# A change to a kernel

A Trainium2 kernel in Tile. Each change is traced through the code before it is run; then its result is given, and at the end why.

## The inputs

From the reference program:

~~~python
D_MODEL = 2048
BATCH = 1
SEQ = 512
DEPTH = 1
BRANCH_WIDTH = 1024
N_BRANCH = 3
A_HEADS = 8
A_KV_HEADS = 2
A_HEAD_DIM = 128
A_WIDTH = A_HEADS * A_HEAD_DIM
IDX_HEADS = 16
IDX_DIM = 64
TOPK_MAX = 256
IDX_SCALE = (IDX_DIM ** -0.5) * (IDX_HEADS ** -0.5)
A_SCALE = A_HEAD_DIM ** -0.5
B_HEADS = 8
B_Q_RANK = 512
B_KV_RANK = 256
B_NOPE = 128
B_ROPE = 64
B_QK_DIM = B_NOPE + B_ROPE
B_V = 128
B_WIDTH = B_HEADS * B_V
B_SCALE = B_QK_DIM ** -0.5
ROPE_THETA = 10000.0
N_MEM = 256
C_HEADS = 4
C_HEAD_DIM = 256
C_WIDTH = C_HEADS * C_HEAD_DIM
C_SCALE = C_HEAD_DIM ** -0.5
REL_BUCKETS = 32
REL_MAX_DIST = 128
Q_BLOCK = 128
EPS = 1e-6
IN_SIZES = (
    A_WIDTH,
    A_KV_HEADS * A_HEAD_DIM,
    A_KV_HEADS * A_HEAD_DIM,
    A_WIDTH,
    IDX_HEADS * IDX_DIM,
    IDX_DIM,
    IDX_HEADS,
    B_Q_RANK,
    B_KV_RANK,
    B_ROPE,
    B_WIDTH,
    C_WIDTH,
    C_WIDTH,
    N_BRANCH * D_MODEL,
)
IN_WIDTH = int(sum(IN_SIZES))
_drawn_inputs = setup_inputs
def setup_inputs(seed: int = 0) -> dict:
    key = jax.random.key(seed)
    ks = jax.random.split(key, 24)
    f32 = jnp.float32
    def nrm(k, shape, fan_in):
        return jax.random.normal(k, shape, f32) * (fan_in ** -0.5)
    def gain(k, shape):
        return 1.0 + 0.02 * jax.random.normal(k, shape, f32)
    x = jax.random.normal(ks[0], (BATCH, SEQ, D_MODEL), f32)
    mem = jax.random.normal(ks[1], (BATCH, N_MEM, D_MODEL), f32)
    positions = jnp.broadcast_to(jnp.arange(SEQ, dtype=jnp.int32)[None, :], (BATCH, SEQ))
    rel_bias = 0.5 * jax.random.normal(ks[2], (REL_BUCKETS, A_HEADS), f32)
    return {
        "x": x,
        "mem": mem,
        "positions": positions,
        "rel_bias": rel_bias,
        "norm_g": gain(ks[3], (DEPTH, D_MODEL)),
        "mem_norm_g": gain(ks[4], (DEPTH, D_MODEL)),
        "w_in": nrm(ks[5], (DEPTH, D_MODEL, IN_WIDTH), D_MODEL),
        "a_q_norm_g": gain(ks[6], (DEPTH, A_HEAD_DIM)),
        "a_k_norm_g": gain(ks[7], (DEPTH, A_HEAD_DIM)),
        "b_q_lat_norm_g": gain(ks[8], (DEPTH, B_Q_RANK)),
        "b_kv_lat_norm_g": gain(ks[9], (DEPTH, B_KV_RANK)),
        "w_b_uq": nrm(ks[10], (DEPTH, B_Q_RANK, B_HEADS * B_QK_DIM), B_Q_RANK),
        "w_b_ukv": nrm(ks[11], (DEPTH, B_KV_RANK, B_HEADS * (B_NOPE + B_V)), B_KV_RANK),
        "b_q_norm_g": gain(ks[12], (DEPTH, B_QK_DIM)),
        "b_k_norm_g": gain(ks[13], (DEPTH, B_QK_DIM)),
        "w_mem_kv": nrm(ks[14], (DEPTH, D_MODEL, 2 * C_WIDTH), D_MODEL),
        "c_q_norm_g": gain(ks[15], (DEPTH, C_HEAD_DIM)),
        "c_k_norm_g": gain(ks[16], (DEPTH, C_HEAD_DIM)),
        "w_branch": nrm(ks[17], (DEPTH, N_BRANCH, BRANCH_WIDTH, D_MODEL), BRANCH_WIDTH),
        "w_out": nrm(ks[18], (DEPTH, D_MODEL, D_MODEL), D_MODEL),
    }
def setup_inputs(seed=0):
    import zlib
    import numpy as np
    out = dict(_drawn_inputs(seed))
    spreads = {}
    factors = {'norm_g': 8.0,
     'mem_norm_g': 8.0,
     'a_q_norm_g': 8.0,
     'a_k_norm_g': 8.0,
     'b_q_lat_norm_g': 8.0,
     'b_kv_lat_norm_g': 8.0,
     'b_q_norm_g': 8.0,
     'b_k_norm_g': 8.0,
     'c_q_norm_g': 8.0,
     'c_k_norm_g': 8.0}
    for name, (base, spread) in spreads.items():
        noise = np.random.default_rng([zlib.crc32(name.encode()), seed]).standard_normal(out[name].shape)
        drawn = base * np.exp(spread * noise) if base else spread * noise
        out[name] = __import__('jax').numpy.asarray(drawn.astype(out[name].dtype))
    for name, factor in factors.items():
        out[name] = (out[name] * factor).astype(out[name].dtype)
    return out
~~~

## The kernel

This version passes the check below. Parts that the changes do not touch are left out, as marked.

~~~python
import math
from contextlib import ExitStack, contextmanager
import numpy as np
import concourse.bass as bass
import concourse.tile as tile
from concourse import mybir
from concourse._compat import with_exitstack
F32 = mybir.dt.float32
F32R = mybir.dt.float32r
BF = mybir.dt.bfloat16
I32 = mybir.dt.int32
AF = mybir.ActivationFunctionType
OP = mybir.AluOpType
# ... lines 14 to 16 left out
P = 128
T = 512
NT = T // P
D = 2048
KT = D // P
# ... lines 22 to 26 left out
AQ, AK, AV, AZ, IQ, IK, IW = 0, 1024, 1280, 1536, 2560, 3584, 3648
BCQ, BCKV, BKPE, BZ = 3664, 4176, 4432, 4496
CQ, CZ, GA = 5520, 6544, 7568
# ... lines 30 to 55 left out
class Plan:
# ... lines 57 to 62 left out
    def cost(self, kind, name, out, aps, accum):
# ... lines 64 to 72 left out
        src = 1
        for x in aps[1:2]:
            src = 1
# ... lines 76 to 118 left out
    def done(name, book, but=None):
        return max((t for k, t in book.get(name, {}).items() if k != but), default=0.0)
    def ready(self, waits, slack, slack_pe):
        t = max([x.next_free() if isinstance(x, Ring) else self.done(x.tensor.name, self.wrote)
                 for x in waits if x is not PE], default=0.0)
        return t + (slack_pe if any(x is PE or isinstance(x, Ring) for x in waits) else slack)
class Slots:
    def __init__(self, plan, pool, line=0):
        self.plan, self.pool, self.past, self.line = plan, pool, {}, line
# ... lines 128 to 132 left out
    def tile(self, shape, dt, name, tag=None, bufs=1):
        tag = tag or name
        new = tag not in self.past
        t = self.pool.tile(shape, dt, name=name, tag=tag, bufs=bufs)
        if new and self.line:
            size = math.prod(shape[1:]) * (2 if dt == BF else 4)
            rest = -((size + 31) // 32 * 32 * bufs) % self.line
            if rest:
                self.pool.tile([P, rest // 4], F32, name="pad_" + tag, tag="pad_" + tag, bufs=1)
        self.plan.read[t.tensor.name] = {"slot": self.free(tag, bufs)}
        self.past.setdefault(tag, []).append(t.tensor.name)
        return t
# ... lines 145 to 147 left out
        self.name, self.n, self.hold, self.held = name, n, hold, set()
# ... lines 149 to 174 left out
        self.gpsimd = Engine(plan, nc.gpsimd, "pool")
        self.sync = Engine(plan, nc.sync, "sync")
    def __getattr__(self, name):
        return getattr(self._nc, name)
# ... lines 179 to 185 stand in the diff
        self.ctx, self.tc, self.nc, self.A, self.out = ctx, tc, Core(tc.nc, self.plan), A, out
    @contextmanager
    def slots(self, name, line=LINE, **k):
        with self.tc.tile_pool(name=name, bufs=1, **k) as p:
            yield Slots(self.plan, p, 0 if "space" in k else line)
    def rsqrt(self, pool, y, v, n):
# ... lines 192 to 196 left out
        for _ in range(3):
# ... lines 198 to 200 left out
    def split(self, hi, lo, src, gain=None):
        nc = self.nc
        if gain is None:
            nc.scalar.activation(hi, src, AF.Copy)
            nc.vector.tensor_tensor(lo, src, hi, op=OP.subtract)
        else:
            nc.scalar.activation(hi, src, AF.Copy, scale=gain)
            nc.vector.scalar_tensor_tensor(lo, src, gain, hi, op0=OP.mult, op1=OP.subtract)
    def chunk(self, w, nk, cols, act, mode, nb, evac, need=None):
        self.chunks.append(dict(w=w if isinstance(w, list) else [w], nk=nk, cols=cols, act=act, mode=mode,
                                nb=nb, evac=evac, need=need))
    def strassen(self, w, kp, ops, sinks, need, **more):
        self.chunks.append(dict(w=w, kp=kp, ops=ops, sinks=sinks, need=need, **more))
    def jobs_of(self, ci, c):
        if "kp" in c:
            return self.strassen_jobs(ci, c)
        jobs = []
        for k in range(0, c["nk"], 2):
            jobs.append(dict(c=c, k=k, raws=[(w, k * P) for w in [c["w"]]], first=k == 0,
                             last=k + 2 >= c["nk"], cols=c["cols"]))
        return jobs
    def strassen_jobs(self, ci, c):
        w, kp = c["w"], c["kp"]
        quarter = lambda i, j, kb: ([w[j]], (i * kp + 2 * kb) * P)
        jobs, sh = [], {}
        nkb = kp // 2
        if isinstance(w, dict):
# ... lines 228 to 230 left out
            return [dict(c=c, kb=kb, p=p, sh=sh, first=kb == 0 and p in ("P1", "P5", "P6", "P7"),
                         last=kb == nkb - 1, raws=[w[p](kb)], cols=512) for p, kb in order]
        for kb in range(nkb):
            g = {}
            for p in ("P1", "P5", "P6", "P7"):
                jobs.append(dict(c=c, kb=kb, p=p, g=g, sh=sh, first=kb == 0, last=kb == nkb - 1, raws=[],
                                 cols=512))
            jobs[-4]["raws"] = [quarter(0, 0, kb), quarter(0, 1, kb), quarter(1, 1, kb)]
        for kb in range(nkb):
            g = {}
            for p in ("P2", "P4", "P3"):
                jobs.append(dict(c=c, kb=kb, p=p, g=g, sh=sh, first=False, last=kb == nkb - 1, raws=[],
                                 cols=512))
            jobs[-3]["raws"] = [quarter(1, 0, kb), quarter(1, 1, kb)]
        return jobs
    def stream(self):
        nc = self.nc
        mm = nc.tensor.matmul
        tt = nc.vector.tensor_tensor
# ... lines 250 to 265 stand in the diff
                    nstr += 1
                else:
                    tag = "wraw"
                tags.setdefault(tag, []).append(len(loads))
# ... lines 270 to 278 stand in the diff
                mine = tags[l["tag"]]
                if l["place"] >= size[l["tag"]] and not loads[mine[l["place"] - size[l["tag"]]]]["done"]:
                    return
                if l["strassen"] and "strassen pool" not in self.flags:
                    return
                pool = self.wp if l["tag"] == "wraw" else self.gp if l["tag"] == "sraw" else self.bp
                r = pool.tile([P, 2, 512], F32, name=l["tag"], tag=l["tag"], bufs=size[l["tag"]])
                if isinstance(l["src"], tuple):
                    pieces, row = l["src"]
                    c0 = 0
                    for w in pieces:
                        c1 = c0 + w.shape[1]
                        nc.sync.dma_start(r[:, :, c0:c1], w[row:row + 2 * P, :].rearrange("(k p) c -> p k c", p=P))
                        c0 = c1
                else:
                    nc.sync.dma_start(r, l["src"]())
                raw[st["nload"]] = r
                st["nload"] += 1
                most -= 1
        def done(*ids):
            for i in ids:
# ... lines 300 to 319 stand in the diff
            if p == "P1":
                g["ids"] = jb["lids"]
                g["11"], g["12"], g["22"] = [raw[i] for i in jb["lids"]]
                if kb == 0:
                    sh["T2"] = self.gp.tile([P, c["kp"], 512], F32, name="T2", tag="t2")
                halves(jb, g["11"], 512)
                tt(g["11"], g["12"], g["11"], op=OP.subtract)
            elif p == "P5":
                tt(sh["T2"][:, 2 * kb:2 * kb + 2], g["22"], g["11"], op=OP.subtract)
                halves(jb, g["11"], 512)
                done(g["ids"][0])
            elif p == "P6":
                tt(g["12"], g["22"], g["12"], op=OP.subtract)
                done(g["ids"][2])
                halves(jb, sh["T2"][:, 2 * kb:2 * kb + 2], 512)
            elif p == "P7":
                halves(jb, g["12"], 512)
                done(g["ids"][1])
            elif p == "P2":
                g["ids"] = jb["lids"]
                g["21"], g["22"] = [raw[i] for i in jb["lids"]]
                t2 = sh["T2"][:, 2 * kb:2 * kb + 2]
                tt(t2, g["21"], t2, op=OP.subtract)
                halves(jb, g["21"], 512)
                done(g["ids"][0])
            elif p == "P4":
                halves(jb, sh["T2"][:, 2 * kb:2 * kb + 2], 512)
            else:
                halves(jb, g["22"], 512)
                done(g["ids"][1])
        def prep_upto(n):
            while st["nprep"] < min(n, len(jobs)):
# ... lines 352 to 359 stand in the diff
        for f in self.first_loads:
            f()
            load_some(1)
        yield "boot"
        def wait(need):
            return need and need not in self.flags
# ... lines 366 to 375 stand in the diff
            while wait(need) or jb["first"] and wait(c.get("start")):
                yield "stall"
            wh, wl = jb["hl"]
            if strassen:
                sets, kb, p = jb["sh"], jb["kb"], jb["p"]
                if jb["first"]:
                    if c.get("pre") and p == "P1":
                        c["pre"]()
                    ring = (self.pg, self.pn)[(self.turn + (p in ("P6", "P7"))) % 2]
                    sets[p] = [ring.bank([P, 512]) for _ in range(2)]
                    if p == "P7":
                        self.turn += 1
                banks = sets[dict(P2="P1", P4="P7", P3="P5").get(p, p)]
# ... lines 389 to 444 left out
    def defer(self, f, last, gap=1):
        self.kept += [f] + [lambda: None] * (gap - 1)
        if last:
            self.later, self.kept = self.later + self.kept, []
    def run(self, main, threads):
        live = [dict(gen=g, wait=()) for g in threads]
# ... lines 451 to 493 left out
        nc, A = self.nc, self.A
# ... lines 495 to 511 left out
    def small_loads(self):
        nc, A, cp = self.nc, self.A, self.cp
        self.cst = cp.tile([P, 33], F32, name="cst")
        nc.gpsimd.dma_start(self.cst, A["consts"])
        def col(name, src, n):
# ... lines 517 to 533 left out
        nc, A, cp = self.nc, self.A, self.cp
# ... lines 535 to 617 left out
    def x_thread(self, pool):
        nc = self.nc
        src = self.A["x"][0]
# ... lines 621 to 652 left out
        self.sp[key] = t
        return t
    def stage(self):
        return self.wp.tile([P, 2, 512], F32, name="stage", tag="ev", bufs=4)
    def to_dram(self, key, nb, cols, scale=None, sums=()):
        nc = self.nc
        dt = self.spill_tile(key, nb, cols)
        box = {}
        def evac(b, p):
            if b % 2 == 0:
                box["st"] = self.stage()
            st = box["st"]
            src, dst = p[:, :cols], st[:, b % 2, :cols]
            sc = 1.0 if scale is None else scale()[:, b:b + 1]
            if b % 2 == 0:
                nc.scalar.activation(dst, src, AF.Copy, scale=sc)
            else:
                if scale is None:
                    nc.vector.tensor_copy(dst, src)
                else:
                    nc.vector.tensor_scalar(dst, src, sc, None, op0=OP.mult)
                nc.gpsimd.dma_start(dt[:, b - 1:b + 1], st[:, :, :cols])
            if b == nb - 1:
                self.flags.add(key)
            def squares():
                for c0, c1, d in sums:
                    junk = self.wp.tile([P, 512], BF, name="junk", tag="junk")
                    nc.scalar.activation(junk[:, :c1 - c0], st[:, b % 2, c0:c1], AF.Square, accum_out=d(b))
                if b == nb - 1:
                    self.flags.add(key + " sums")
            if sums:
                self.defer(squares, b == nb - 1)
        return evac
    def silu_to_dram(self, key):
        nc = self.nc
        dt = self.spill_tile(key, 4, 512)
        box = {}
        def evac(b, p):
            if b % 2 == 0:
                box["st"] = self.stage()
            st = box["st"][:, b % 2]
            nc.scalar.activation(st, p, AF.Tanh, scale=0.5)
            nc.vector.scalar_tensor_tensor(st, st, 1.0, p, op0=OP.add, op1=OP.mult)
# ... lines 696 to 736 stand in the diff
        for i, (key, n, gain, (hi, lo)) in enumerate((("bcq", 512, self.g_bl, self.cqT),
                                                      ("bckv", 256, self.g_bk, self.ckT))):
            yield key + " sums"
            raw = self.lp.tile([P, NT, 512], F32, name="lraw", tag="lraw", bufs=1)
            nc.gpsimd.dma_start(raw[:, :, :n], self.sp[key][:, :, :n])
# ... lines 742 to 744 left out
            yield [raw, ss]
            nc.vector.tensor_scalar(v, ss, 1.0 / n, EPS, op0=OP.mult, op1=OP.add)
            self.rsqrt(self.lp, rs, v, NT)
            nc.vector.tensor_tensor(raw[:, :, :n], raw[:, :, :n], bc(rs, [P, NT, n], 2), op=OP.mult)
            for k in range(n // P):
                yield [raw, self.pb]
                pt = self.pb.bank([P, 512])
                for t in range(NT):
                    nc.tensor.transpose(pt[:, t * P:(t + 1) * P], raw[:, t, k * P:(k + 1) * P], self.ident)
# ... lines 754 to 756 left out
    def kpe_thread(self):
# ... lines 758 to 760 left out
        raw = pool.tile([P, NT, 64], F32, name="kpe_raw")
        nc.gpsimd.dma_start(raw, self.sp["bckv"][:, :, 256:320])
        self.kpe = self.pers.tile([P, NT, 64], F32, name="kpe")
# ... lines 764 to 772 left out
        tt(x, src, bc(g, [P, NT, 64], 1), op=OP.mult)
# ... lines 774 to 781 left out
        st = pool.tile([P, 4], F32, name=tag + "st", tag=tag + "st", bufs=2)
# ... lines 783 to 785 left out
        nc.scalar.activation(pr, ps, AF.Exp, bias=st[:, 1:2], scale=scale, accum_out=st[:, 2:3])
# ... lines 787 to 789 left out
    def c_thread(self):
        nc = self.nc
        yield "gates"
        with self.slots("cpool", side="right") as pool:
            def load(h):
                c, j = divmod(h, 2)
                sl = slice(j * 256, (j + 1) * 256)
                q = pool.tile([P, NT, 256], F32, name="c_q", tag="c_q")
                k = pool.tile([P, 2, 256], F32, name="c_k", tag="c_k")
                v = pool.tile([P, 2, 256], F32, name="c_v", tag="c_v")
                nc.gpsimd.dma_start(q, self.sp["cq%d" % c][:, :, sl])
                nc.gpsimd.dma_start(k, self.sp["ck%d" % c][:, :, sl])
                nc.gpsimd.dma_start(v, self.sp["cv%d" % c][:, :, sl])
                return q, k, v
# ... lines 804 to 848 left out
    def c_part(self, t2):
        nc = self.nc
        for h in range(4):
# ... lines 852 to 854 left out
            def til(shape, dt, name):
                return pool.tile(shape, dt, name="c%d_%s" % (t2, name), tag="c%d_%s" % (t2, name))
            pr = til([P, 2, 256], F32, "pr")
# ... lines 858 to 870 left out
            for i in range(2):
                t = 2 * t2 + i
                yield from self.softmax(pool, pr[:, i], pg[:, i], rs[:, t:t + 1], "c%d_" % t2)
            yield [pr, ring]
            pt = ring.bank([P, 2, 2, P])
            for m in range(2):
                for i in range(2):
                    nc.tensor.transpose(pt[:, m, i], pr[:, i, m * P:(m + 1) * P], self.ident)
            yield [pt]
            self.split(ph, pl, pt)
            yield [ph, pl, vh, vl, ring]
            po = ring.bank([P, 2, 256])
            for d in range(2):
                ds_ = slice(d * P, (d + 1) * P)
                n = 0
                for m in range(2):
                    for a, b in ((vh, ph), (vh, pl), (vl, ph)):
                        nc.tensor.matmul(po[:, d], a[:, m, ds_], b[:, m].rearrange("p a b -> p (a b)"),
# ... lines 889 to 898 stand in the diff
        yield "ukv3"
        yield "kpe"
        yield "latents done"
        with self.slots("bpool") as pool:
            self.flags.add("bpool")
            def load(h):
                c, j = divmod(h, 2)
                q = pool.tile([P, NT, 192], F32, name="b_q", tag="b_q")
                kv = pool.tile([P, NT, 256], F32, name="b_kv", tag="b_kv")
                nc.gpsimd.dma_start(q, self.sp["uq%d" % c][:, :, j * 192:(j + 1) * 192])
                nc.gpsimd.dma_start(kv, self.sp["ukv%d" % c][:, :, j * 256:(j + 1) * 256])
                return q, kv
            q, kv = load(0)
            yield "ukv3 sums"
# ... lines 913 to 920 left out
            for h in range(8):
# ... lines 922 to 948 left out
                self.split(qh, ql, p1, self.g_bqn)
# ... lines 950 to 952 left out
                nc.scalar.activation(qs[:64], p2[:64], AF.Copy)
                for o in (64, 0):
                    nc.scalar.activation(rh[o:o + 64], p2[64:], AF.Copy)
                nc.vector.tensor_tensor(qs[64:], p2[:64], qs[:64], op=OP.subtract)
                for o in (64, 0):
                    nc.vector.tensor_tensor(rl[o:o + 64], p2[64:], rh[64:], op=OP.subtract)
                yield [p3]
                self.split(kh, kl, p3, self.g_bkn)
# ... lines 961 to 968 stand in the diff
                yield "B part %d" % tp
            yield "idx"
        self.flags.add("B")
    def b_part(self, tp):
        nc = self.nc
        for h in range(8):
            yield "b%d" % h
            pool, rs, vh, vl, qh, ql, kh, kl, qs, rh, rl = self.b_now
            ring = self.pbs[tp]
            nblk = 2 * tp + 2
            def til(shape, dt, name, bufs=1):
                return pool.tile(shape, dt, name="b%d_%s" % (tp, name), tag="b%d_%s" % (tp, name), bufs=bufs)
            ph = til([P, nblk, 2, P], F32R, "ph")
            pl = til([P, nblk, 2, P], F32R, "pl")
            for i in range(2):
                t = 2 * tp + i
                S = (t + 1) * P
                ts = slice(t * P, S)
                yield [kh, kl, qh, ql, qs, rh, rl, ring]
                pg = ring.bank([P, 512])
                for n, (a, b) in enumerate(((qh, kh), (qh, kl), (ql, kh), (qs, rh), (qs, rl))):
# ... lines 990 to 996 stand in the diff
                for b in range(t + 1):
                    nc.tensor.transpose(pt[:, b], pr[:, b * P:(b + 1) * P], self.ident)
                yield [pt]
                self.split(ph[:, :t + 1, i], pl[:, :t + 1, i], pt[:, :t + 1])
            yield [ph, pl, vh, vl, ring]
            po = ring.bank([P, 2, P])
            for b in range(nblk):
                i0 = 0 if b < nblk - 1 else 1
                for n, (x, y) in enumerate(((vh, ph), (vh, pl), (vl, ph))):
                    nc.tensor.matmul(po[:, i0:], x[:, b], y[:, b, i0:],
# ... lines 1007 to 1016 stand in the diff
        yield "C"
        yield "iq1"
        yield "bpool"
        with self.slots("ipool") as pool:
            ikw = pool.tile([P, NT, 80], F32, name="ikw")
            nc.gpsimd.dma_start(ikw, self.sp["bckv"][:, :, 320:400])
            def load(hp):
                c, j = divmod(hp, 4)
                q = pool.tile([P, 512], F32, name="i_q", tag="i_q", bufs=2)
                nc.gpsimd.dma_start(q, self.sp["iq%d" % c][:, j])
                return q
            q = load(0)
# ... lines 1029 to 1043 left out
            def finish(pd, t, h):
                S = (t + 1) * P
# ... lines 1046 to 1052 left out
            for hp in range(8):
                yield [q]
                s0 = pool.tile([P, 512], F32R, name="i_s0", tag="i_s0", bufs=2)
# ... lines 1056 to 1062 left out
                for t in range(1, NT):
                    for a, st in ((0, s0), (1, s1)):
                        S = (t + 1) * P
# ... lines 1066 to 1079 left out
            for t in range(1, NT):
                S = (t + 1) * P
                nc.vector.tensor_tensor(sc[t][:, t * P:], sc[t][:, t * P:], self.mlow, op=OP.add)
                wk = pool.tile([P, 512], F32, name="i_wk", tag="i_wk")
                for r in range(TOPK // 8):
                    src = sc[t] if r == 0 else wk[:, :S]
# ... lines 1086 to 1108 left out
        nc, A, pool = self.nc, self.A, self.ap
# ... lines 1110 to 1165 left out
    def a_bias(self, t, bm):
        nc, pool = self.nc, self.ap
        S = (t + 1) * P
# ... lines 1169 to 1174 left out
        st = compare(*steps[0])
        for x, (b, jq) in enumerate(steps):
# ... lines 1177 to 1190 left out
            part = [[pb[:, :, i, 4 * g:4 * g + 4].rearrange("p g h s -> p h s g") for i in range(2)]
# ... lines 1192 to 1196 left out
    def a_heads(self, t, g):
# ... lines 1198 to 1200 left out
        S = (t + 1) * P
        vs = slice(g * P, (g + 1) * P)
        def til(shape, dt, name, bufs=1):
            return pool.tile(shape, dt, name="a%d_%s" % (g, name), tag="a%d_%s" % (g, name), bufs=bufs)
        def load(j):
            q = til([P, 2, P], F32, "q", 2)
            nc.gpsimd.dma_start(q, self.sp["aq%d" % g][:, t, j * 256:(j + 1) * 256])
            return q
        q = load(0)
        for j in range(2):
# ... lines 1211 to 1233 left out
            pr = self.bm[t][g][:, 2 * j:2 * j + 2]
# ... lines 1235 to 1247 left out
            halves = []
            for b0 in range(0, t + 1, 2):
# ... lines 1250 to 1252 left out
                yield [pr, ring]
                pt = ring.bank([P, 2, 2, P])
                for b in range(nb):
                    for i in range(2):
                        nc.tensor.transpose(pt[:, b, i], pr[:, i, (b0 + b) * P:(b0 + b + 1) * P],
# ... lines 1258 to 1260 left out
                self.split(ph[:, :nb], pl[:, :nb], pt[:, :nb])
                halves += [(ph, pl, b0 + b, b) for b in range(nb)]
            yield [ph, pl, ring]
            po = ring.bank([P, 2, P])
            for ph, pl, b, i in halves:
                for n, (x, y) in enumerate(((vh, ph), (vh, pl), (vl, ph))):
                    nc.tensor.matmul(po, x[:, b, vs], y[:, i], start=(b == 0 and n == 0),
                                     stop=(b == t and n == 2))
            yield [po]
# ... lines 1270 to 1276 stand in the diff
        self.swap_rings()
        with self.slots("apool") as self.ap:
            self.bm = {}
            yield from self.a_prepare()
            self.flags.add("a ready")
            for t in range(NT):
# ... lines 1283 to 1285 left out
                self.bm[t] = [self.ap.tile([P, 4, (512, 384)[t % 2 == 0]], F32, name="bm", tag="bm%d" % (t % 2), bufs=2) for _ in range(2)]
                yield from self.a_bias(t, self.bm[t])
# ... lines 1288 to 1336 left out
    def strassen_chunk(self, w, to, final=None, done=None, tail=False):
        nc = self.nc
        tt = nc.vector.tensor_tensor
        box = {}
# ... lines 1341 to 1347 left out
        def sinks(p, t, sets):
# ... lines 1349 to 1352 left out
            elif p == "P6":
                if t == 0:
                    box["u2"] = self.gp.tile([P, 2, 512], F32, name="u2", tag="ev2", bufs=2)
# ... lines 1356 to 1387 left out
    def gate_chunk(self, n, c, tail):
        g = self.sp["g%d" % n]
        col = GA + n * D + c * 1024
        win = self.A["w_in"][0]
# ... lines 1392 to 1395 left out
    def rows_chunk(self, keys, cols, sums):
        nc = self.nc
        for key in keys:
            self.spill_tile(key, NT, 512)
        left = {key: NT for key in keys}
        def done(st, i, j):
            for t in range(2):
                def squares(t=t):
                    for c0, c1, d in sums[j]:
                        junk = self.wp.tile([P, 512], BF, name="junk", tag="junk")
                        nc.scalar.activation(junk[:, :c1 - c0], st[:, t, c0:c1], AF.Square, accum_out=d(2 * i + t))
                    left[keys[j]] -= 1
                    if not left[keys[j]]:
                        self.flags.add(keys[j])
                        self.flags.add(keys[j] + " sums")
                self.defer(squares, True, 1)
        win = self.A["w_in"][0]
        self.strassen_chunk([win[:, c:c + 512] for c in cols],
                            lambda i, j: self.sp[keys[j]][:, 2 * i:2 * i + 2], None, done)
# ... lines 1415 to 1417 left out
    def t_thread(self):
# ... lines 1419 to 1421 left out
        for c in range(2):
            b = {(i, j): self.w_out_half(i, c, j) for i in range(2) for j in range(2)}
            sums = {n: self.dp.tile([P, 2, 4, 512], F32, name="w" + n) for n in ("T1", "T2", "T3", "T4")}
# ... lines 1425 to 1427 left out
            for n in ("T1", "T3", "T2", "T4"):
                for q in range(2):
                    nc.gpsimd.dma_start(sums[n][:, q], start[n][q])
                    yield
                    yield
            for x, adds in enumerate(([("T1", b[0, 1]), ("T3", b[1, 1])],
                                      [("T2", [sums["T1"][:, q] for q in range(2)])],
                                      [("T4", [sums["T2"][:, q] for q in range(2)])])):
                yield "strassen %d" % (first + 4 * c + 1 + x)
                for n, src in adds:
                    for q in range(2):
                        nc.gpsimd.dma_start(sums[n][:, q], src[q], accum_op=OP.add)
                        yield
                        yield
        self.flags.add("w sums")
    def u_place(self, k, name):
        return self.hp[0].tile([P, 4, T], F32R, name=name, tag="h%s%d" % ("hl"[k % 2], k // 2))
    def u_tile(self, k):
        return self.u_place(k, "u").rearrange("p (x k) t -> p x k t", x=2)
# ... lines 1447 to 1484 stand in the diff
            for x in range(2):
                if pair and n in "EO":
                    op = self.u_place(2 * "EO".index(n) + x, "m" + n)
                else:
                    op = self.tp.tile([P, 4, 256 if n == "A1" else 512], F32R, name="m%s%d%d" % (n, pair, x))
                self.m_ops[pair, n].append(op)
        return self.m_ops[pair, n]
    def branch_chunk(self, i, n, c):
        nc = self.nc
        box = {}
        cs = slice(c * 512, (c + 1) * 512)
        def get(key, tag, h, bufs):
            g = self.bp.tile([P, 2, 512], F32, name=tag, tag=tag, bufs=bufs)
            nc.gpsimd.dma_start(g, self.sp[key][:, 2 * h:2 * h + 2, cs])
            return g
        def act(k):
            if c == 3 and k and k % 2 == 0:
                self.flags.add("u%d out %d" % (n, k // 2 - 1))
            if k == 4:
                box["g"] = [get("g%d" % n, "yg", h, 2) for h in range(2)]
                if i:
                    box["m"] = [get("m%d" % (i - 1), "ym", h, 2) for h in range(2)]
            u = self.u[n][k // 2]
            return u[:, 0, k % 2], u[:, 1, k % 2]
        def evac(b, p):
            if i == 2 and b == 0:
                assert c < 2 or "m0 3" in self.flags
                box["sum"] = self.m_sum[c] = self.tp.tile([P, NT, 512], F32, name="m", bufs=2)
            whole = box["g"][b // 2]
            g = whole[:, b % 2]
            nc.vector.scalar_tensor_tensor(g, g, 1.0, p, op0=OP.add, op1=OP.mult)
            if i == 2:
# ... lines 1517 to 1524 stand in the diff
                if i:
                    nc.vector.tensor_tensor(g, box["m"][b // 2][:, b % 2], g, op=OP.add)
                if b % 2:
                    nc.gpsimd.dma_start(self.sp["m%d" % i][:, b - 1:b + 1, cs], whole)
            self.defer(rest, b == 3, 1)
        def post():
# ... lines 1531 to 1534 left out
            pair, odd = divmod(c, 2)
# ... lines 1536 to 1542 left out
            def halves(d):
                pt = box[d]
                nc.scalar.activation(taken(d)[1], pt.rearrange("p (t x) -> p t x", t=NT), AF.Copy, scale=0.5)
                hi, lo = self.m_op(pair, "A2" if odd else "A1")
                src = pt if odd else pt[:, :256]
                nc.scalar.activation(hi[:, d], src, AF.Copy, scale=0.5)
                nc.vector.scalar_tensor_tensor(lo[:, d], src, 0.5, hi[:, d], op0=OP.mult, op1=OP.subtract)
                if not odd:
                    self.flags.add("m%d A1 %d" % (pair, d))
                elif d == 3:
                    self.flags.add("m%d turned" % pair)
            def sums(d):
# ... lines 1555 to 1582 left out
    def out_chunk(self, c):
        nc = self.nc
        tt = nc.vector.tensor_tensor
        box = {}
# ... lines 1587 to 1589 left out
        def load(i):
            box[i] = self.tp.tile([P, 2, 1024], F32, name="x_r", tag="m", bufs=2)
            nc.gpsimd.dma_start(box[i], x[:, 2 * i:2 * i + 2, cs])
# ... lines 1593 to 1595 left out
        def sinks(p, t, sets):
# ... lines 1597 to 1601 left out
            elif p == "P6":
                if t == 0:
                    box["u2"], box["u3"] = [self.bp.tile([P, 2, 512], F32, name="u%d" % i, tag="ym", bufs=2)
                                            for i in (2, 3)]
                tt(box["u2"][:, t], box["p1"][:, t], sets["P6"][t], op=OP.subtract)
            elif p == "P7":
                u2, u3 = box["u2"][:, t], box["u3"][:, t]
# ... lines 1609 to 1625 left out
        def raw(i, j):
            return lambda kb: lambda: self.w_out_half(i, c, j)[kb // 2][:, kb % 2 * 2:kb % 2 * 2 + 2]
        def ready(n):
# ... lines 1629 to 1639 left out
        def pre():
            self.turn = 1 - c
            if c:
                load(1)
                load(0)
# ... lines 1645 to 1648 left out
    def build(self):
        ctx, tc, A = self.ctx, self.tc, self.A
        self.flags, self.sp, self.chunks, self.later, self.kept = set(), {}, [], [], []
# ... lines 1652 to 1654 left out
        self.wp = pool("wp")
# ... lines 1656 to 1660 left out
        self.dp = pool("dp", space=DRAM)
        self.pg = Ring(self.plan, ctx.enter_context(tc.tile_pool(name="pg", bufs=4, space=PSUM)), "pg", 4)
# ... lines 1663 to 1691 left out
        def close_h():
            hpool2.close()
            self.bp = bpool.enter_context(self.slots("bp", side="right", reuse_waits="tile"))
# ... lines 1695 to 1704 left out
        self.a_ss = self.cp.tile([P, NT, 10], F32, name="a_ss")
# ... lines 1706 to 1708 left out
        self.h = [[self.hp[q // 2].tile([P, 4, T], F32R, name="h%s%d" % (x, q)) for x in "hl"] for q in range(4)]
        self.act_h = lambda k: tuple(x[:, k % 4] for x in self.h[k // 4])
        win = A["w_in"][0]
        spool = ExitStack()
        sp = spool.enter_context(self.slots("spool"))
        lpool = ExitStack()
        memh = sp.tile([P, KT, NM], F32R, name="memh")
        meml = sp.tile([P, KT, NM], F32R, name="meml")
        def pre(f):
            self.chunks[-1]["pre"] = f
        def one(x, b):
            return x[:, b:b + 1]
        wm = A["w_mem_kv"][0]
        for c in range(4):
            key = ("ck0", "ck1", "cv0", "cv1")[c]
            sums = [(j * 256, j * 256 + 256, lambda b, h=2 * c + j: one(self.c_ss[:, h], 4 + b))
                    for j in range(2 if c < 2 else 0)]
            self.chunk(wm[:, c * 512:(c + 1) * 512], KT, 512, lambda k: (memh[:, k], meml[:, k]), "tm", 2,
                       self.to_dram(key, 2, 512, lambda: self.mem_rs, sums), lambda k: "mem%d" % (k + 1))
        def iq_chunk(c):
            self.chunk(win[:, IQ + c * 512:IQ + (c + 1) * 512], KT, 512, self.act_h, "fm", 4,
                       self.to_dram("iq%d" % c, 4, 512), lambda k: "x%d" % (k + 1))
        iq_chunk(0)
        pre(lambda: self.flags.add("iq0 begun"))
        self.chunk([win[:, BCKV:BCKV + 320], win[:, IK:IK + 80]], KT, 400, self.act_h, "tm", 4, self.to_dram(
            "bckv", 4, 400, sums=[(0, 256, lambda b: one(self.l_ss[:, 1], b)),
                                  (256, 320, lambda b: one(self.l_ss[:, 2], b))]), "strassen pool")
        self.chunks[-1]["ring"] = lambda: self.pn
        self.rows_chunk(["cq0", "cq1"], [CQ, CQ + 512], [
            [(h * 256, h * 256 + 256, lambda b, h=2 * c + h: one(self.c_ss[:, h], b)) for h in range(2)]
            for c in range(2)])
# ... lines 1740 to 1745 stand in the diff
            for c in range(2):
                self.gate_chunk(n, c, n == 0 and c == 1)
        iq_chunk(1)
        pre(close_gates)
        wu = A["w_b_uq"][0]
        for c in range(4):
            sums = [(j * 192, j * 192 + 192, lambda b, h=2 * c + j: one(self.b_ss[:, h], b)) for j in range(2)]
            self.chunk(wu[:, c * 384:(c + 1) * 384], 4, 384,
                       lambda k: (self.cqT[0][:, k], self.cqT[1][:, k]), "tm", 4,
                       self.to_dram("uq%d" % c, 4, 384, sums=sums), "bcqT")
        wk = A["w_b_ukv"][0]
        for c in range(4):
            sums = [(j * 256, j * 256 + P, lambda b, h=2 * c + j: one(self.b_ss[:, h], 4 + b)) for j in range(2)]
# ... lines 1759 to 1787 stand in the diff
        self.g_m = self.cp.tile([P, KT], F32, name="g_m")
        g_rows = self.cp.tile([KT, P], F32, name="g_rows")
        self.mem_in = [sp.tile([P, 2, 512], F32, name="px", tag="px", bufs=8) for _ in range(4)]
        src = A["mem"][0].rearrange("(t p) d -> p t d", p=P)
        load = self.nc.sync.dma_start
        def mem_load(a, b):
            q = a // 512
            load(self.mem_in[q][:, :, a - q * 512:b - q * 512], src[:, :, a:b])
# ... lines 1796 to 1798 left out
        def gains():
            pt = self.pb.bank([P, KT])
            self.nc.tensor.transpose(pt, g_rows, self.ident[:KT, :KT])
            self.nc.scalar.activation(self.g_m, pt, AF.Copy)
# ... lines 1803 to 1818 left out
def kernel(**inputs):
# ... lines 1820 to 1824 left out
    A = {name: nc.dram_tensor(name, a.shape, mybir.dt.from_np(a.dtype), kind="ExternalInput").ap()
# ... lines 1826 to 1831 left out
~~~

## The check

Each version is built for the chip and then run in the instruction-level simulator with its race detector on. The run must end, and the outputs must be finite and agree with the reference within bounds. A version can fail by a data race, a semaphore race, a deadlock, NaN or inf, wrong values, a read of memory that it has not written, or a refusal by the build. The simulator fills memory that was never written with NaN and refuses most reads of bytes that still belong to an earlier tile. Tile gives a tile its slot at its first write; tiles of one tag take their slots in the order in which the code first writes them, while other ready work may be reordered; a deadlock over slots is found when the kernel is built. The race detector takes semaphore waits and drains, with what follows from them, as order. Queue order serves between TensorE's matmuls and transposes, except in the row-tile case below; on another engine it does not order a compute instruction's write after an earlier compute instruction's read, whatever the distance. It also counts as data races, when nothing orders them, two engines on one PSUM bank and 32-partition quadrant, reads included; two matmuls from different row tiles of one tiling mode into one bank and quadrant; and two Pool instructions in which different Q7 cores both read or both write the same 16 partitions, the cores being counted from each operand's start partition. A wait on an engine's compute instruction covers its earlier compute instructions. Most reads of SBUF or PSUM bytes last written under another tensor's name are refused, padding included.

## Change 1, to the kernel above

~~~diff
--- before.py
+++ after.py
@@ -179,7 +179,7 @@
 def bc(ap, shape, axis):
     return ap.unsqueeze(axis).to_broadcast(shape)
 class Kern:
-    LOOK = 2
+    LOOK = 3
     NRAW = 3
     def __init__(self, ctx, tc, A, out):
         self.plan = Plan()
@@ -250,16 +250,15 @@
         jobs = []
         for ci, c in enumerate(self.chunks):
             jobs += self.jobs_of(ci, c)
-        for ji, jb in enumerate(x for x in jobs if "kp" in x["c"]):
-            jb["extra"] = ji % 4 == 3
-            jb["ready"] = isinstance(jb["c"]["w"], dict)
+        for jb in jobs:
+            jb["ready"] = "kp" in jb["c"] and isinstance(jb["c"]["w"], dict)
         loads, tags = [], {}
         nstr = 0
         for ji, jb in enumerate(jobs):
             jb["lids"] = []
             for r in jb["raws"]:
                 if jb.get("ready"):
-                    tag = "wraw" if nstr % 7 < 3 else "so"
+                    tag = "wraw" if nstr % 5 < 3 else "so"
                     nstr += 1
                 elif "kp" in jb["c"]:
                     tag = "wraw" if nstr % 6 < 3 else "sraw"
@@ -270,9 +269,9 @@
                 jb["lids"].append(len(loads))
                 loads.append(dict(src=r, tag=tag, place=len(tags[tag]) - 1, done=False,
                                   strassen="kp" in jb["c"] and not jb["ready"]))
-        size = dict(wraw=self.NRAW, sraw=3, so=4)
+        size = dict(wraw=self.NRAW, sraw=3, so=2)
         raw = {}
-        st = dict(nload=0, nprep=0)
+        st = dict(nload=0, nprep=0, adds=[])
         def load_some(most):
             while st["nload"] < len(loads) and most > 0:
                 l = loads[st["nload"]]
@@ -300,20 +299,31 @@
                 loads[i]["done"] = True
                 raw.pop(i)
             load_some(99)
+        def new_pair():
+            return [self.wp.tile([P, 2, 512], F32R, name=n, tag=n, bufs=4) for n in ("whi", "wlo")]
+        def halves_by_dma(jb, src):
+            h, l = new_pair()
+            nc.scalar.activation(h, src, AF.Copy)
+            nc.scalar.activation(l, h, AF.Copy, scale=-1.0)
+            jb["hl"] = (h, l)
+            (w,), row = jb["raws"][0]
+            st["adds"].append((st["nprep"], lambda: nc.gpsimd.dma_start(
+                l, w[row:row + 2 * P, :].rearrange("(k p) c -> p k c", p=P), accum_op=OP.add)))
+        def add_upto(n):
+            while st["adds"] and st["adds"][0][0] <= n:
+                st["adds"].pop(0)[1]()
         def halves(jb, src, w):
-            if jb.get("extra") and jb["ready"]:
-                h, l = [self.bp.tile([P, 2, 512], F32R, name=n, tag="yg", bufs=2) for n in ("whi", "wlo")]
-            else:
-                pool, bufs = (self.gp, 1) if jb.get("extra") else (self.wp, 3)
-                h = pool.tile([P, 2, 512], F32R, name="whi", tag="whi", bufs=bufs)
-                l = pool.tile([P, 2, 512], F32R, name="wlo", tag="wlo", bufs=bufs)
+            h, l = new_pair()
             self.split(h[:, :, :w], l[:, :, :w], src)
             jb["hl"] = (h, l)
         def prep(jb):
             c, w = jb["c"], jb["cols"]
             if "kp" not in c or jb["ready"]:
                 i, = jb["lids"]
-                halves(jb, raw[i][:, :, :w], w)
+                if c.get("dma"):
+                    halves_by_dma(jb, raw[i])
+                else:
+                    halves(jb, raw[i][:, :, :w], w)
                 done(i)
                 return
             g, sh, p, kb = jb["g"], jb["sh"], jb["p"], jb["kb"]
@@ -352,8 +362,6 @@
                 jb = jobs[st["nprep"]]
                 if "kp" in jb["c"] and not jb["ready"] and "hops" not in self.flags:
                     return
-                if jb.get("extra") and jb["ready"] and "m sums" not in self.flags:
-                    return
                 load_some(99)
                 prep(jb)
                 st["nprep"] += 1
@@ -366,10 +374,11 @@
         for ji, jb in enumerate(jobs):
             c = jb["c"]
             strassen = "kp" in c
-            prep_upto(ji + 1 + min(self.LOOK + strassen, ji))
+            prep_upto(ji + 1 + min(self.LOOK, ji))
             while st["nprep"] <= ji:
                 yield "stall"
                 prep_upto(ji + 1)
+            add_upto(ji + self.LOOK - 1)
             need = c["need"]
             if callable(need):
                 need = need(jb["p"], jb["kb"]) if strassen else need(jb["k"])
@@ -696,41 +705,6 @@
             if b % 2:
                 nc.gpsimd.dma_start(dt[:, b - 1:b + 1], box["st"])
         return evac
-    def gated_chunk(self, n, c):
-        nc = self.nc
-        dt = self.sp["u%d%d" % (n, c)] = self.dp.tile([P, 2, 4, 512], F32, name="sp_u")
-        key = "ABC"[n]
-        box = {}
-        new = lambda name: self.wp.tile([P, 2, 512], F32, name=name, tag="ev", bufs=4)
-        def act(k):
-            if k == 8 and n == 1 and c == 1:
-                self.flags.add("z half")
-            if k == 8:
-                box["o"] = [new("zo") for _ in range(2)]
-                for h, o in enumerate(box["o"]):
-                    nc.gpsimd.dma_start(o, self.sp["o%s%d" % (key, c)][:, 2 * h:2 * h + 2])
-            return self.act_h(k)
-        def evac(b, p):
-            if b % 2 == 0:
-                box["s"] = new("zs")
-            st, o = box["s"], box["o"][b // 2]
-            s = st[:, b % 2]
-            nc.scalar.activation(s, p, AF.Tanh, scale=0.5)
-            nc.vector.scalar_tensor_tensor(s, s, 1.0, p, op0=OP.add, op1=OP.mult)
-            if b % 2 == 0:
-                return
-            def gated():
-                nc.vector.scalar_tensor_tensor(st, st, 0.5, o, op0=OP.mult, op1=OP.mult)
-            def halves():
-                h, l = o.bitcast(F32R), st.bitcast(F32R)
-                self.split(h, l, st)
-                nc.gpsimd.dma_start(dt[:, 0, b - 1:b + 1], o)
-                nc.gpsimd.dma_start(dt[:, 1, b - 1:b + 1], st)
-            self.defer(gated, False, 2)
-            self.defer(halves, b == 3, 1)
-        col = (AZ, BZ, CZ)[n] + c * 512
-        self.chunk(self.A["w_in"][0, :, col:col + 512], KT, 512, act, "fm", 4, evac,
-                   lambda k: (key if n != 1 or c else "B heads") if k == 8 else None)
     def latent_thread(self):
         nc = self.nc
         yield "gates"
@@ -889,10 +863,10 @@
                                          start=(n == 0), stop=(n == 5))
                         n += 1
             yield [po]
-            o = til([P, 2, 256], F32, "o")
+            o = pr
             nc.scalar.activation(o, po, AF.Copy)
             self.flags.add("C%d %d" % (t2, h))
-            nc.gpsimd.dma_start(self.sp["oC%d" % c][:, 2 * j:2 * j + 2, t2 * 256:(t2 + 1) * 256], o)
+            nc.scalar.dma_start(self.sp["oC%d" % c][:, 2 * j:2 * j + 2, t2 * 256:(t2 + 1) * 256], o)
         self.flags.add("C part %d" % t2)
     def b_thread(self):
         nc = self.nc
@@ -961,8 +935,6 @@
                 self.split(vh, vl, kv[:, :, P:])
                 if h < 7:
                     q, kv = load(h + 1)
-                if h == 4:
-                    self.flags.add("B heads")
                 self.b_now = (pool, rs, vh, vl, qh, ql, kh, kl, qs, rh, rl)
                 self.flags.add("b%d" % h)
             for tp in range(2):
@@ -990,7 +962,7 @@
                     nc.tensor.matmul(pg[:, :S], a[:, ts], b[:, :S], start=(n == 0), stop=False)
                 nc.tensor.matmul(pg[:, ts], self.identb, self.mnegb, start=False, stop=True)
                 yield [pg]
-                pr = til([P, nblk * P], F32, "pr", 1 + tp)
+                pr = til([P, nblk * P], F32, "pr")
                 yield from self.softmax(pool, pr[:, :S], pg[:, :S], rs[:, t:t + 1], "b%d_" % tp)
                 yield [pr, ring]
                 pt = ring.bank([P, NT, P])
@@ -1007,10 +979,10 @@
                                      start=(b == 0 and n == 0), stop=(b == nblk - 1 and n == 2),
                                      skip_group_check=True)
             yield [po]
-            o = til([P, 256], F32, "o")
+            o = pr[:, :256]
             nc.scalar.activation(o, po.rearrange("p a b -> p (a b)"), AF.Copy)
             self.flags.add("B%d %d" % (tp, h))
-            nc.gpsimd.dma_start(self.sp["oB%d" % (h // 4)][:, h % 4, tp * 256:(tp + 1) * 256], o)
+            nc.scalar.dma_start(self.sp["oB%d" % (h // 4)][:, h % 4, tp * 256:(tp + 1) * 256], o)
         self.flags.add("B part %d" % tp)
     def idx_thread(self):
         nc = self.nc
@@ -1270,7 +1242,7 @@
             ring.release(po)
             o = til([P, 2, P], F32, "o")
             nc.scalar.activation(o, po, AF.Copy)
-            nc.gpsimd.dma_start(self.sp["oA%d" % g][:, 2 * j:2 * j + 2, t * P:(t + 1) * P], o)
+            nc.scalar.dma_start(self.sp["oA%d" % g][:, 2 * j:2 * j + 2, t * P:(t + 1) * P], o)
     def a_bias_thread(self):
         yield "B"
         yield "aq1"
@@ -1447,38 +1419,37 @@
     def u_thread(self):
         nc = self.nc
         self.u = {}
-        yield "z half"
-        for n in (2, 1):
+        for n in (2, 1, 0):
             self.u[n] = []
+            last = None
+            if n == 2:
+                yield "z half"
             for k in range(4):
-                if n == 1:
-                    yield "u2 out %d" % k
-                u = self.u_tile(k)
-                self.u[n].append(u)
+                s, o = self.stage(), self.stage()
                 c, b = divmod(2 * k, 4)
-                (nc.sync if n == 2 else nc.gpsimd).dma_start(u.bitcast(F32), self.sp["u%d%d" % (n, c)][:, :, b:b + 2])
-                self.flags.add("u%d%d" % (n, k))
-        yield "A"
-        def load(k):
-            s, o = [self.bp.tile([P, 2, 512], F32, name="u_" + x, tag="so", bufs=4) for x in "so"]
-            c, b = divmod(2 * k, 4)
-            nc.gpsimd.dma_start(s, self.sp["s0%d" % c][:, b:b + 2])
-            nc.gpsimd.dma_start(o, self.sp["oA%d" % c][:, b:b + 2])
-            return s, o
-        ahead = [load(0), load(1)]
-        self.u[0] = []
-        for k in range(4):
-            s, o = ahead.pop(0)
-            yield [s, o]
-            nc.vector.scalar_tensor_tensor(s, s, 0.5, o, op0=OP.mult, op1=OP.mult)
-            yield "u1 out %d" % k
-            u = self.u_tile(k)
-            self.u[0].append(u)
-            yield [s]
-            self.split(u[:, 0], u[:, 1], s)
-            if k < 2:
-                ahead.append(load(k + 2))
-            self.flags.add("u0%d" % k)
+                nc.sync.dma_start(s, self.sp["s%d%d" % (n, c)][:, b:b + 2])
+                if k == 0:
+                    for x in (("C",), ("B part 0", "B part 1"), ("A",))[2 - n]:
+                        yield x
+                nc.sync.dma_start(o, self.sp["o%s%d" % ("ABC"[n], c)][:, b:b + 2])
+                if last:
+                    yield from self.gate(n, k - 1, *last)
+                last = s, o
+                if n == 2:
+                    yield from self.gate(n, k, *last)
+                    last = None
+            if last:
+                yield from self.gate(n, 3, *last)
+    def gate(self, n, k, s, o):
+        yield [s, o]
+        self.nc.vector.scalar_tensor_tensor(o, s, 0.5, o, op0=OP.mult, op1=OP.mult)
+        if n < 2:
+            yield "u%d out %d" % (n + 1, k)
+        u = self.u_tile(k)
+        yield [o]
+        self.split(u[:, 0], u[:, 1], o)
+        self.u[n].append(u)
+        self.flags.add("u%d%d" % (n, k))
     def m_op(self, pair, n):
         if (pair, n) not in self.m_ops:
             self.m_ops[pair, n] = []
@@ -1517,8 +1488,6 @@
                 m = box["sum"][:, b]
                 def add():
                     nc.vector.tensor_tensor(m, box["m"][b // 2][:, b % 2], g, op=OP.add)
-                    if b == 3 and c == 3:
-                        self.flags.add("m sums")
                 self.defer(add, b == 3, 1)
                 return
             def rest():
@@ -1740,6 +1709,8 @@
         self.rows_chunk(["bcq", "akv"], [BCQ, AK], [
             [(0, 512, lambda b: one(self.l_ss[:, 0], b))],
             [(g * P, g * P + P, lambda b, g=g: one(self.a_ss[:, b], 8 + g)) for g in range(2)]])
+        self.rows_chunk(["aq0", "aq1"], [AQ, AQ + 512], [
+            [(j * P, j * P + P, lambda b, h=4 * c + j: one(self.a_ss[:, b], h)) for j in range(4)] for c in range(2)])
         for n in range(3):
             self.spill_tile("g%d" % n, NT, D)
         for n in (2, 1, 0):
@@ -1759,29 +1730,27 @@
             self.chunk(wk[:, c * 512:(c + 1) * 512], 2, 512,
                        lambda k: (self.ckT[0][:, k], self.ckT[1][:, k]), "tm", 4,
                        self.to_dram("ukv%d" % c, 4, 512, sums=sums), "bckvT")
-        for c in range(2):
-            sums = [(j * P, j * P + P, lambda b, h=4 * c + j: one(self.a_ss[:, b], h)) for j in range(4)]
-            self.chunk(win[:, AQ + c * 512:AQ + (c + 1) * 512], KT, 512, self.act_h, "tm", 4,
-                       self.to_dram("aq%d" % c, 4, 512, sums=sums))
-            if c == 0:
-                self.chunks[-1]["start"] = "kpe"
-                pre(lambda: (lpool.close(), self.flags.add("latents done")))
         for key in "ABC":
             for c in range(2):
                 self.spill_tile("o%s%d" % (key, c), 4, 512)
-        for c in range(2):
-            self.gated_chunk(2, c)
-        for c in range(2):
-            col = AZ + c * 512
-            self.chunk(win[:, col:col + 512], KT, 512, self.act_h, "fm", 4, self.silu_to_dram("s0%d" % c))
-        for c in range(2):
-            self.gated_chunk(1, c)
+        for n in (2, 0, 1):
+            for c in range(2):
+                col = (AZ, BZ, CZ)[n] + c * 512
+                act = self.act_h
+                if n == 1 and c == 1:
+                    act = lambda k: (k == 8 and self.flags.add("z half"), self.act_h(k))[1]
+                self.chunk(win[:, col:col + 512], KT, 512, act, "fm", 4, self.silu_to_dram("s%d%d" % (n, c)))
+                self.chunks[-1]["dma"] = True
+                if n == 2 and c == 0:
+                    self.chunks[-1]["start"] = "kpe"
+                    pre(lambda: (lpool.close(), self.flags.add("latents done")))
         self.chunks[-1]["post"] = close_h
         for i in range(2):
             self.spill_tile("m%d" % i, NT, D)
         for i, n in enumerate((2, 1, 0)):
             for c in range(4):
                 self.branch_chunk(i, n, c)
+                self.chunks[-1]["dma"] = i < 2
         self.m_ops, self.m_sum = {}, {}
         for c in range(2):
             self.out_chunk(c)
~~~

### Trace

1. The hunks, in order.
 - `LOOK` goes 2 to 3.
 - In `stream`, `extra` goes, `ready` is set on all jobs, the ready tags go from `nstr % 7` to `nstr % 5`, `so` drops 4 to 2, and `adds` is new.
 - `new_pair` takes `whi`/`wlo` from `wp` with 4 slots; `halves_by_dma` and `add_upto` are new.
 - The `m sums` gate and the `+ strassen` lookahead go.
 - `gated_chunk` goes.
 - `c_part` and `b_part` write their result into `pr` and store from the scalar queue; `B heads` goes; B's `pr` has one slot.
 - `a_heads` stores from the scalar queue.
 - `u_thread` is rewritten with `gate`, on `ev` tiles.
 - The `m sums` flag goes.
 - `build`: `aq0`/`aq1` become a `rows_chunk`, six silu chunks replace the gated ones, and `dma` is set on some chunks.

2. Prep depth against slots. At job ji, `prep_upto(ji + 1 + min(self.LOOK, ji))` prepares through ji+3. Trips: ji=0 prepares 0; ji=1 prepares through 2; ji=2 through 4; ji=3 through 6; then one more each trip. At ji=10, job 13 takes the pair of job 9, whose matmuls the loop has already emitted. Live pairs are 10 to 13, four of four. No pair waits on a matmul that comes later in the code.

3. Is every accumulate emitted before its matmul? `st["adds"].append((st["nprep"], ...` runs inside `prep`, before `st["nprep"] += 1`, so the stored number is the job's own index. `add_upto(ji + self.LOOK - 1)` issues indices up to ji+2 and stands after the loop that guarantees `nprep > ji`. Job 13 is prepared at 10 and added at 11; a job prepared late at ji is added in the same trip. The list is in index order, so `st["adds"][0][0] <= n` skips nothing.

4. Values of `halves_by_dma`. `h` is src rounded to F32R, `l` is `-h` exactly, then `l += w`, so `l = w - h`, the same remainder as `split`. The raw tile was loaded from `w[row:row + 2 * P, :].rearrange("(k p) c -> p k c", p=P)`, the same expression. `(w,), row` unpacks because `chunk` wraps a lone w in a list; the printed flagged chunks (silu) are one 512-column slice each. The branch chunk call is left out, so its width is not printed.

5. Is the operand legal? Source is F32 DRAM, destination an F32R SBUF tile, issued from gpsimd. The Trainium skill's DMA page makes both accumulation and a cast, a float32r destination included, SWDGE-only, and gpsimd is that path. It does not speak of the two in one DMA; nothing printed forbids it. The same page warns that accumulation reads the destination and writes later, so other writers must be waited for. The only other writer is the ACT write of `l`, which Tile tracks, and the matmul reads after the DMA's semaphore. Each destination element is named once.

6. Load tags. `nstr` counts Strassen loads; `kp` is not printed beside `rows_chunk`, but one kb takes 3 loads in the first loop and 2 in the second. At most three raws are live, and all are `done` by P7 or P3, before the next group's first job; `wraw` and `sraw` have three slots each, so any phase fits. Ready jobs use one raw each, released in `prep`. Sequence three `wraw`, two `so` matches sizes 3 and 2; a load that cannot go waits for an earlier `done`. The `so` tiles come from `self.bp`, which `close_h` opens at the last silu chunk, before branch jobs; the first `so` load comes after the branch loads, in load order. Closed.

7. Removed waits. `m sums` had one reader, now gone. `B heads` was read only in `gated_chunk`. `latents done` and the `lpool.close()` move from the aq chunk to the first silu chunk, still with `start` = `kpe` and after the ukv chunks, so `b_thread` still gets its flag. `aq1` and its sums flag come from `rows_chunk`, which adds `keys[j]` and `keys[j] + " sums"`. The squares write `a_ss[:, b]` column h with h=4c+j, bound by default argument, the columns the old code wrote. The spill is `NT, 512`, read as `[:, t, ...]`. Closed.

8. C and B results in `pr`. C: `pr` is [P,2,256], the size of `o`; its transposes are emitted before the ACT write, and Tile orders the write after the PE reads. B: `o = pr[:, :256]` is the second i's tile, of 256 elements for tp=0 and 512 for tp=1; its transposes precede. One slot: i=1's first write follows i=0's transposes in the code. The next head's `pr` waits for the scalar-queue store, itself emitted right after the ACT write, so no cycle. The stores have no cast, which HWDGE allows.

9. `u_thread`: who wrote what it reads? `s20`, `s21` are evacuated chunks before (1,1) sets `z half` at k=8. `s10` belongs to the chunk before. `s11` is read at n=1, k=2, and the loop reaches that only after `gate` for k=0, which yields on `u2 out 0`. That flag is set in `act` of the n=2 branch chunk with c==3, after `s11`'s evacuation. Indices agree: `divmod(2 * k, 4)` gives (0,0),(0,2),(1,0),(1,2), and `silu_to_dram` writes `dt[:, b - 1:b + 1]` of the same 4-block layout. The o tiles are read after `C`, the two B part flags, and `A`. Tile orders the DRAM accesses.

10. Slots of `ev` (4). n=2 gates each pair before the next, so two are held. For n=1 the loads of k=1 precede `gate(0)`: s0, o0, s1, o1 fill four. Could the evacuation of `s11` then find none? In `gate`, s0's last read, the `scalar_tensor_tensor`, is emitted before the yield on `u2 out 0`; only o0, s1, o1 wait for the branch. One slot stays free. The two `st` tiles of the silu chunk pass through it in turn, each released by its own store. Slots come from a free pool, so no cycle is shown. The branch chunks allocate nothing from `ev`. From k=1 to k=2, o0 is split before s2 loads. Closed, with little margin.

11. u tiles. `u_tile` takes tags of `hp[0]`, freed for n=2 by the last chunk passing k=8 with h[0], h[1] already read, and for later n by the `out` flags. `self.u[n].append(u)` precedes the flag, and `act` indexes `self.u[n][k // 2]`. `split` writes F32R from F32, both in SBUF. A right order for n=2, 1, 0 matches `branch_chunk`'s loop.

12. Space. `wp` gains one slot in two tags of 2·512·4 = 4096 bytes: 8192 bytes. `gp` loses 8192 (the `extra` pair), `bp` loses 8192 (`so`), `cpool` and `bpool` lose their `o` tiles and a `pr`. While `spool` or `apool` stands beside the h tiles, nothing printed pays the 8 KiB back. The totals of `cp`, `apool` and others are left out, so the sum cannot be formed; this risk stays open.

13. Weighing. No certain fault appears. The riskiest new access is the accumulating DMA into `wlo`; `add_upto(ji + self.LOOK - 1)` puts it before the matmul in code, and Tile's tracking orders it after the ACT write. Residual risks, in order: space for 8 KiB more in `wp`, the build's view of accumulation into F32R, and the tight `ev` count. The forecast is a pass.

Verdict before the run: it passes the check (chance of passing: 70 in 100).

### Result

The version passed the check. It also gave the right result on a Trainium2 chip.

## Why change 1 passed

A near version deadlocked:

~~~text
DeadlockException: Deadlock detected!
Tile stage_11840 (needed by I-11841, InstActivation from kernel.py::117) is waiting for a slot of tag 'ev' of pool 'wp' (bufs=4); all of that tag's slots are held by stage_11747, stage_11748, stage_11795, stage_11796.
Tile wraw_11875 (needed by I-11876, InstDMACopy from kernel.py::117) is waiting for a slot of tag 'wraw' (without tag= or offset=, a tile's tag is its name) of pool 'wp' (bufs=3); all of that tag's slots are held by wraw_11699, wraw_11737, wraw_11803.
[cut]
~~~

From that version to this one:

~~~diff
--- before.py
+++ after.py
@@ -1433,8 +1433,12 @@
                         yield x
                 nc.sync.dma_start(o, self.sp["o%s%d" % ("ABC"[n], c)][:, b:b + 2])
-                if k:
+                if last:
                     yield from self.gate(n, k - 1, *last)
                 last = s, o
-            yield from self.gate(n, 3, *last)
+                if n == 2:
+                    yield from self.gate(n, k, *last)
+                    last = None
+            if last:
+                yield from self.gate(n, 3, *last)
     def gate(self, n, k, s, o):
         yield [s, o]
~~~

The weakest point is the tag `ev`: four slots in `wp`, shared by the silu evacuations and by `u_thread`'s `s, o = self.stage(), self.stage()`. The thread starts on `z half`, set at k=8 of the last silu chunk, so that chunk still has to take two `stage` tiles of its own for blocks 0 to 3.

In this version n=2 runs `yield from self.gate(n, k, *last)` and `last = None` within each k. A pair's reads are therefore written before the next pair is taken, and n=2 holds two of the four slots.

The near version called `gate(n, k - 1, *last)` only after loading pair k, for n=2 as well, so two pairs filled `ev`. Its message shows this: `stage_11840`, needed by an InstActivation, waits while `stage_11747`, `stage_11748`, `stage_11795` and `stage_11796`, two pairs of consecutive numbers, hold all four. The `wraw_11875` wait is listed with it. That these are n=2 pairs and that 11840 is the silu chunk's tile is likely; the message names neither.

The deciding rule comes from the message and the code: a tile needs a free slot of its tag, a slot is freed only after its tile's last access, and under this kernel's `tc.manual_schedule()` an engine does not run a later-written access ahead of one that waits. For n=1 the lookahead stays, behind `B part 0` and `B part 1`; that this always falls after the last evacuation is not printed.

The trace in hindsight. Step 10 decided it, with "n=2 gates each pair before the next, so two are held". Its n=1 part is incomplete: four slots are held until the first `scalar_tensor_tensor` is written, after `yield [s, o]`; only then is one free.

Step 6 is false: "At most three raws are live". `load_some(99)` loads ahead into three `wraw` and three `sraw` slots, up to six; three is what one group uses. Its conclusion stands.

Steps 4, 5 and 12 rested on left-out lines or on no stated rule: the branch chunk's call, accumulation into F32R, and the space total. The pass on simulator and chip settles the F32R accumulation and space for this kernel.

To carry over. When a thread takes staging tiles from a tag that a still-running evacuation also uses, count the tiles whose last read is not yet written at each yield against `bufs`, and check that one remains for the evacuation.
